# A change to a kernel

A Trainium2 kernel in raw Bass. Each change is traced through the code before it is run; then its result is given, and at the end why.

## The inputs

From the reference program:

~~~python
D_MODEL = 1024
BATCH = 1
SEQ = 1024
DEPTH = 1
DEC_BATCH = 8
DEC_SEQ = 1
PAST_LEN = 1024
PAGE_SIZE = 128
MIX_WIDTH = D_MODEL
HEAD_DIM = 64
CONV_A_WIDTH = MIX_WIDTH // 4
CONV_A_KERNEL = 31
H_DELTA = (3 * MIX_WIDTH) // (8 * HEAD_DIM)
H_FOX = (3 * MIX_WIDTH) // (8 * HEAD_DIM)
DELTA_WIDTH = H_DELTA * HEAD_DIM
FOX_WIDTH = H_FOX * HEAD_DIM
SHORT_CONV = 4
DELTA_CHUNK = 64
Q_BLOCK = 128
FORGET_BIAS_INIT = 2.0
D_FF = ((-(-8 * D_MODEL // 3) + 255) // 256) * 256
SPLITS = [
    CONV_A_WIDTH,
    2 * CONV_A_WIDTH,
    2 * CONV_A_WIDTH + 3 * DELTA_WIDTH,
    2 * CONV_A_WIDTH + 4 * DELTA_WIDTH,
    2 * CONV_A_WIDTH + 4 * DELTA_WIDTH + H_DELTA,
    2 * CONV_A_WIDTH + 4 * DELTA_WIDTH + 2 * H_DELTA,
    2 * CONV_A_WIDTH + 4 * DELTA_WIDTH + 2 * H_DELTA + 3 * FOX_WIDTH,
]
N_IN = SPLITS[-1] + H_FOX
kernel_name = 'hymba_conformer_gdn_fox_step'
~~~

The reference program's inputs, by name, type and shape:

~~~text
x_prompt: float32 [1, 1024, 1024]
x_sample: float32 [8, 1, 1024]
cache_k: float32 [1, 80, 128, 6, 64]
cache_v: float32 [1, 80, 128, 6, 64]
cache_logf: float32 [1, 80, 128, 6]
page_table: int32 [8, 8]
state_conv_a: float32 [1, 8, 30, 256]
state_conv_b: float32 [1, 8, 3, 1152]
state_delta: float32 [1, 8, 6, 64, 64]
w_in: float32 [1, 1024, 3218]
conv_a_w: float32 [1, 31, 256]
conv_a_b: float32 [1, 256]
ln_a_g: float32 [1, 256]
ln_a_b: float32 [1, 256]
conv_b_w: float32 [1, 4, 1152]
a_log: float32 [1, 6]
dt_bias: float32 [1, 6]
norm_b_g: float32 [1, 64]
f_bias: float32 [1, 6]
w_out: float32 [1, 1024, 1024]
g_pre_mix: float32 [1, 1024]
g_post_mix: float32 [1, 1024]
g_pre_ffn: float32 [1, 1024]
g_post_ffn: float32 [1, 1024]
w_gate: float32 [1, 1024, 2816]
w_up: float32 [1, 1024, 2816]
w_down: float32 [1, 2816, 1024]
~~~

## The kernel

This version passes the check below. Parts that the changes do not touch are left out, as marked.

~~~python
from contextlib import ExitStack
import concourse.bass as bass
import numpy as np
from concourse import mybir
F32 = mybir.dt.float32
F32R = mybir.dt.float32r
I32 = mybir.dt.int32
ALU = mybir.AluOpType
ACT = mybir.ActivationFunctionType
AX_X = mybir.AxisListType.X
P = 128
D = 1024
SEQ = 1024
NS = 8
T = SEQ + NS
KD = D // P
# ... lines 17 to 20 left out
HD = 64
H = 6
PAIRS = H // 2
DW = H * HD
# ... lines 25 to 29 left out
NC = SEQ // P
# ... lines 31 to 41 left out
T_A, T_GATE, T_QB, T_KB, T_VB, T_Z, T_QC, T_KC = 0, 2, 4, 7, 10, 13, 16, 19
# ... lines 43 to 52 left out
O_VTOK = O_CONST + 16640
O_PROJ = O_VTOK + 9 * NV * 4 + 24
O_H = O_PROJ + NPROJ * T * 4
O_W = O_H + 2 * KD * T * 4
O_END = 229344
COLS = KD * T * 4
# ... lines 59 to 72 left out
def semaphores(nc, ctx, *names):
    got = [nc.alloc_semaphore(n) for n in names]
    ctx.own.extend(got)
    return got
# ... lines 77 to 114 left out
    at = nc.alloc_sbuf_tensor_at
# ... lines 116 to 127 left out
    at = nc.alloc_sbuf_tensor_at
    far = O_H + COLS
    mid = O_PROJ + 2 * COLS
    m.o_first = (1, 2, 3, 0, 4, 5, 6, 7)
# ... lines 132 to 135 left out
    m.o_hi = at("mo_o_hi", [P, KD, D], F32R, offset=far)
    m.o_raw = [at(f"mo_o_raw{k}", [P, D], F32, offset=lo_at[k]) for k in range(KD)]
    m.o_lo = [at(f"mo_o_lo{k}", [P, D], F32R, offset=lo_at[k]) for k in range(KD)]
# ... lines 139 to 151 left out
class RowNorm:
    def __init__(self, nc, ctx, tag, off):
        at = nc.alloc_sbuf_tensor_at
        self.sums, self.mean, self.root, self.work = [
            at(f"{tag}_{t}", [P, NC + 1], F32, offset=off + n * 64) for n, t in enumerate(("sums", "mean", "root", "work"))]
        self.squared, self.with_eps, self.rooted, self.inverted, self.chain = semaphores(
            nc, ctx, *[f"{tag}_{n}" for n in ("squared", "with_eps", "rooted", "inverted", "chain")])
        self.steps = 0
    def square(self, act, src, junk, c, n):
        act.activation(junk, src, ACT.Square, accum_out=self.sums[0:n, c:c + 1]).then_inc(self.squared, 1)
# ... lines 162 to 185 left out
    def factor(self, c, n):
        return self.root[0:n, c:c + 1]
# ... lines 188 to 206 left out
        at = nc.alloc_sbuf_tensor_at
# ... lines 208 to 211 left out
def load_norm_rows(nc, m, h_hi, h_lo):
    with Phase(nc) as ctx:
        at = nc.alloc_sbuf_tensor_at
# ... lines 215 to 232 left out
        ps = ctx.enter_context(nc.psum_tensor("ps_rows", [P, 4, 512], F32))
        (ident_in, g_in, const_in, params_in, gate_cols_in, w_hi_cut, w_lo_cut, scaled, turned, hi_done, lo_done, multiplied, copied,
         cleared, cols_turned, cols_done, warm, next_cut) = semaphores(
# ... lines 236 to 238 left out
        x_in = semaphores(nc, ctx, *[f"x_in{n}" for n in range(4)])
        w_in = semaphores(nc, ctx, *[f"wv_in{k}" for k in range(KD)])
        w = m.w_in[0].rearrange("(k p) n -> p k n", p=P)
        with nc.Block() as block:
            @block.sync
            def _(sp):
# ... lines 245 to 250 left out
                sp.dma_start(g_rows[:], m.g_pre_mix[0:1, :].to_broadcast([P, D])).then_inc(g_in, 16)
# ... lines 252 to 292 left out
            def _(act):
                def square(c):
                    n = rows_of(c)
                    act.wait_ge(x_in[c % 4], 16 * (c // 4 + 1))
                    if c >= 3:
                        act.wait_ge(turned, c - 2)
                    norm.square(act, x[c % 4][0:n], xs[c % 3][0:n], c, n)
                    norm.take_root(act, c, c, n)
                def turn(c):
                    n = rows_of(c)
                    act.wait_ge(turned, c + 1)
                    act.copy(h_hi[:, :, tokens(c)], ps_t[c % 2][:, :, 0:n]).then_inc(hi_done, 1)
                def copy_rows(c):
# ... lines 306 to 309 left out
                    act.copy(m.vtok[0:n, c], ps[0:n, c % 4, 0:NV]).then_inc(copied, 1)
# ... lines 311 to 336 left out
            def _(dve):
# ... lines 338 to 346 left out
                def turn(c):
                    n = rows_of(c)
                    dve.wait_ge(hi_done, c + 1)
                    dve.tensor_tensor(h_lo[:, :, tokens(c)], ps_t[c % 2][:, :, 0:n], h_hi[:, :, tokens(c)].bitcast(F32),
                                      ALU.subtract).then_inc(lo_done, 1)
# ... lines 352 to 376 left out
            def _(pe):
                def turn(c):
                    n = rows_of(c)
                    pe.wait_ge(scaled, c + 1)
                    if c >= 2:
                        pe.wait_ge(lo_done, c - 1)
                    for k in range(KD):
                        last = pe.transpose(ps_t[c % 2][:, k, 0:n], xs[c % 3][0:n, k * P:(k + 1) * P], m.ident[0:n, 0:n])
                    last.then_inc(turned, 1)
# ... lines 386 to 415 left out
def project_and_convolve(nc, m, h_hi, h_lo, begun):
    with Phase(nc) as ctx:
        at = nc.alloc_sbuf_tensor_at
# ... lines 419 to 445 left out
        part = in_z("part", [P, NS])
# ... lines 447 to 480 left out
        main = [ctx.enter_context(nc.psum_tensor(f"pc_main{s}", [P, NG, 512], F32)) for s in range(2)]
        side = [ctx.enter_context(nc.psum_tensor(f"pc_side{s}", [P, 512], F32)) for s in range(2)]
        (w_hi, w_lo, multiplied, act_out, conv_links, b_conv, b_raw, silu_done, squared, u_done, zeroed, a_conv,
         a_samples, b_samples, states_in, sum_rooted, sum_inverted, a_squared, a_eps, a_rooted,
         a_inverted, a_centred, a_scaled, filled, emptied_dve, emptied_act, chain, stored, a_stored, b_stored) = semaphores(
# ... lines 486 to 490 left out
        k_stored = semaphores(nc, ctx, *[f"pc_k_stored{b0}" for b0 in range(2)])
        args, exps, ones, logs, gates_done, later_summed, own_done, k_own_stored, gates_stored, inv_hi, head_cut = semaphores(
            nc, ctx, *["gt_" + n for n in ("args", "exps", "ones", "logs", "done", "later_summed", "own_done", "k_own_stored", "stored", "inv_hi", "head_cut")])
        cum_exps, beta_exp_done = semaphores(nc, ctx, "gt_cum_exps", "gt_beta_exp")
# ... lines 495 to 537 left out
        with nc.Block() as block:
# ... lines 539 to 586 left out
            def _(pe):
                def fill(n):
# ... lines 589 to 663 left out
                    elif kind == "gates":
                        pe.wait_ge(gates_done, 1)
                        for k in range(2):
                            into = bank[:, k * NC * H:(k + 1) * NC * H].rearrange("p (c b i) -> p c b i", b=2, i=PAIRS)
# ... lines 668 to 676 left out
                    elif kind == "c_sum":
# ... lines 678 to 680 left out
                        for t0 in range(1, NC):
                            last = pe.matmul(c_of(t0), m.ones[:], logf[:, 0:NC - t0], start=False, stop=(t0 == NC - 1),
                                             skip_group_check=True)
# ... lines 684 to 856 left out
            def _(dve):
# ... lines 858 to 884 left out
                def conv(s):
                    j = s - CONV[0]
                    ps, tile = main[s % 2], m.proj[:, T_QB + j]
# ... lines 888 to 893 left out
                    dve.tensor_copy(raw_b[:, j], ps[:, 2, SEQ - KB + 1 - 2 * TG:TG]).then_inc(b_raw, 1)
# ... lines 895 to 1056 left out
def delta_rule(nc, m):
    with Phase(nc) as ctx:
        at = nc.alloc_sbuf_tensor_at
# ... lines 1060 to 1086 left out
        ps = ctx.enter_context(nc.psum_tensor("dl_ps", [P, 8, 512], F32))
        heads = lambda b: ps[:, b, 0:W].rearrange("p (n t) -> p n t", n=2 * PAIRS)
        stage = (4, 5)
        update, out = 6, 7
# ... lines 1091 to 1098 left out
        (state_zero, keep_ready, qd_ready, diff_added, gram_done, rows_done, uw_done, ws_done, s_done,
         o_done, q_spread, q_exp_done, decay_done, u_copied, w_copied, o_copied, q_copied,
         beta_decayed, lt_done, qk_done, ke_done, kd_done, vb_done, v_new_done, s_added, keys_used,
         first_masked, tt_init) = semaphores(nc, ctx, *["dl_" + n for n in names])
        slot_names = ("x_done", "tt_done", "x_copied", "t_added", "t_turned")
        x_done, tt_done, x_copied, t_added, t_turned = [
            semaphores(nc, ctx, *[f"dl_{n}{s}" for s in range(2)]) for n in slot_names]
        keys_in = semaphores(nc, ctx, *[f"dl_keys_in{p}" for p in range(3)])
        scored = semaphores(nc, ctx, *[f"dl_scored{p}" for p in range(3)])
# ... lines 1108 to 1113 left out
        with nc.Block() as block:
# ... lines 1115 to 1137 left out
            def _(act):
# ... lines 1139 to 1142 left out
                def copy_query(c):
# ... lines 1144 to 1146 left out
                    act.copy(q_rows[:], ps[:, 2 * (c % 2) + 1, 0:DW]).then_inc(q_copied, 1)
# ... lines 1148 to 1165 left out
                def copy_out(c):
                    act.wait_ge(o_done, 2 * c + 2)
                    act.copy(m.yT[:, 2:2 + PAIRS, c * P:(c + 1) * P].rearrange("p i (b t) -> p i b t", b=2),
                             ps[:, out, 0:W].rearrange("p (b i t) -> p i b t", b=2, i=PAIRS)).then_inc(o_copied, 1)
# ... lines 1170 to 1192 left out
            def _(pool):
# ... lines 1194 to 1203 left out
                def first_t(c):
                    turned = tt[c % 3][:, 1]
# ... lines 1206 to 1208 left out
                    pool.tensor_tensor(turned, lt[c % 3][:], over_n(m.levels[:, 0]), ALU.mult).then_inc(first_masked, 1)
                    pool.wait_ge(first_masked, c + 1)
                    pool.tensor_tensor(turned, turned, over_n(m.eye64[:]), ALU.add).then_inc(tt_init, 1)
# ... lines 1212 to 1246 left out
            def _(dve):
# ... lines 1248 to 1271 left out
                def new_values(c, b):
# ... lines 1273 to 1277 left out
                    part = ps[:, update, 0:PAIRS * HD].rearrange("p (i d) -> p i d", i=PAIRS)
                    dve.tensor_tensor(v_new[:], u[:, b * PAIRS:(b + 1) * PAIRS], part, ALU.add).then_inc(v_new_done, 1)
# ... lines 1280 to 1364 left out
            def _(pe):
# ... lines 1366 to 1392 left out
                def gram(c):
# ... lines 1394 to 1399 left out
                    for n, e in pair_up:
                        i = n % PAIRS
                        into = ps[half(e), stage[n // PAIRS], i * P:(i + 1) * P].rearrange("p (k t) -> p k t", k=2)
# ... lines 1403 to 1428 left out
                def from_state(c, b):
# ... lines 1430 to 1442 left out
                    for i in range(PAIRS):
                        for e in range(2):
                            pe.matmul(heads(out)[half(e), b * PAIRS + i], m.state[half(e), i],
                                      qd[c % 4][half(e), b * PAIRS + i], start=(i == 0), stop=False,
                                      skip_group_check=True)
                def from_values(c, b):
# ... lines 1449 to 1454 left out
                    for i in range(PAIRS):
                        for e in range(2):
                            last = pe.matmul(heads(out)[half(e), b * PAIRS + i], v_new[half(e), i],
                                             qk[c % 4][half(e), b * PAIRS + i], start=False, stop=True,
                                             skip_group_check=True)
# ... lines 1460 to 1495 left out
def attend(nc, m):
    with Phase(nc) as ctx:
        at = nc.alloc_sbuf_tensor_at
# ... lines 1499 to 1544 left out
        ps = ctx.enter_context(nc.psum_tensor("at_ps", [P, 8, 512], F32))
# ... lines 1546 to 1551 left out
        wide = lambda g: slice(g * 512, (g + 1) * 512)
        (s_done, masked, maxed, exp_done, filled, emptied_dve, emptied_act, pv_done, y_done, rows_set, sample_mixed,
         qkv_copied, inv_done) = semaphores(
# ... lines 1555 to 1557 left out
        (states_in, ab_ready, keys_ready, logf_added, peaked, diag_done, shifted, p_done, den_summed, dx_used, decayed,
         stored, squared, small_ready, rooted, inverted, hl_zeroed, hi_done, chain, topped, den_chain, gated) = semaphores(
# ... lines 1560 to 1563 left out
        values_in = semaphores(nc, ctx, *[f"as_values_in{s}" for s in range(3)])
        bias_in = [m.first_bias_in] + semaphores(nc, ctx, "at_bias_in1", "at_bias_in2")
# ... lines 1566 to 1628 left out
        with nc.Block() as block:
# ... lines 1630 to 1665 left out
            def _(pool):
# ... lines 1667 to 1675 left out
                def beside(what):
# ... lines 1677 to 1684 left out
                    elif what[0] == "norm":
                        i, g = what[1:]
                        wait_emptied(pool, what)
                        part = m.yT[:, 2 + i, wide(g)]
                        pool.tensor_tensor(part, part, m.proj[:, T_Z + i, wide(g)], ALU.mult).then_inc(gated, 1)
                    elif what[0] == "norm_last":
                        wait_emptied(pool, what)
                        part = m.yT[:, 2:2 + PAIRS, SEQ:T]
                        pool.tensor_tensor(part, part, m.proj[:, T_Z:T_Z + PAIRS, SEQ:T], ALU.mult).then_inc(gated, 1)
# ... lines 1694 to 1710 left out
            def _(pe):
# ... lines 1712 to 1723 left out
                def fill(n):
# ... lines 1725 to 1751 left out
                    elif kind == "dx":
# ... lines 1753 to 1757 left out
                        for c in range(2):
                            b = 2 * k + c
                            into = bank[:, c * DW // 2:(c + 1) * DW // 2].rearrange("p (i d) -> p i d", i=PAIRS)
# ... lines 1761 to 1812 left out
                    elif kind == "values":
# ... lines 1814 to 1816 left out
                        for g in range(NPAGE):
                            for c, b in enumerate(GROUPS[s]):
                                last = pe.matmul(bank[c * 32:c * 32 + H, 0:DW], m.fs_p[:, b, g],
                                                 sample_values[c][:, g], start=(g == 0), stop=(g == NPAGE - 1),
                                                 skip_group_check=True)
# ... lines 1822 to 1826 left out
                def values(u):
# ... lines 1828 to 1832 left out
                    for b in range(i + 1):
                        for e in range(2):
                            last = pe.matmul(out[half(e)], m.vtok[:, b, j * P + e * HD:j * P + (e + 1) * HD],
                                             pt[u % 2][:, e * (i + 1) + b], start=(b == 0), stop=(b == i),
                                             skip_group_check=True)
# ... lines 1838 to 1851 left out
            def turned(eng, copy, n):
# ... lines 1853 to 1860 left out
            def _(act):
# ... lines 1862 to 1866 left out
                def empty(n):
                    what, bank = items[n], bank_of(n)
                    kind = what[0]
                    if kind == "turn":
                        turned(act, act.copy, n).then_inc(emptied_act, 1)
# ... lines 1872 to 1906 left out
                def beside(what):
# ... lines 1908 to 1911 left out
                    elif what[0] == "square":
                        act.wait_ge(qkv_copied, 1)
                        act.activation(sq[:, what[1]], m.yT[:, 2 + what[1], 0:SEQ], ACT.Square).then_inc(squared, 1)
                    elif what == ("o", 1):
                        wait_emptied(act, what)
                        act.wait_ge(p_done, 2)
                        act.activation(sq_last[:], m.yT[:, 2:2 + PAIRS, last_chunk], ACT.Square).then_inc(squared, 1)
# ... lines 1919 to 1928 left out
                for u in range(U):
# ... lines 1930 to 1941 left out
                    if u == U - 4:
                        k = m.o_first[0]
                        act.wait_ge(m.o_in[k], 16)
                        act.copy(m.o_hi[:, k], m.o_raw[k][:]).then_inc(m.o_hi_cut, 1)
            @block.vector
            def _(dve):
# ... lines 1948 to 1958 left out
                def finish(u):
                    j, i = units[u]
                    dve.wait_ge(pv_done, u + 1)
                    dve.tensor_copy(m.yT[:, 5 + j, i * P:(i + 1) * P], out).then_inc(y_done, 1)
                def mix_samples():
                    mixed = Chain(dve, sample_mixed)
# ... lines 1965 to 1974 left out
                def empty(n):
                    what, bank = items[n], bank_of(n)
                    kind = what[0]
                    if kind == "turn":
                        turned(dve, dve.tensor_copy, n).then_inc(emptied_dve, 1)
# ... lines 1980 to 1985 left out
                    elif kind == "top":
                        dve.tensor_tensor(m.fs_s[:], m.fs_s[:], bank[:, 0:N].rearrange("p (b h) -> p b h", b=NS).unsqueeze(
                            2).broadcast_to([P, NS, NPAGE, H]), ALU.subtract).then_inc(shifted, 1)
# ... lines 1989 to 2003 left out
                    elif kind == "sums":
                        i = what[1]
                        if i < PAIRS:
                            into = small[:, 0, 0:NC * H].rearrange("p (c h) -> p c h", h=H)[:, :, 2 * i:2 * i + 2]
                            sums = bank[:, 0:2 * NC].rearrange("p (c e) -> p c e", e=2)
                        else:
                            into, sums = small[:, 0, NC * H:], bank[:, 0:H]
                        dve.tensor_scalar(into, sums, 1.0 / HD, RMS_EPS, ALU.mult, ALU.add).then_inc(small_ready, 1)
# ... lines 2012 to 2022 left out
                    elif kind == "fin":
                        j, g = what[1:]
                        dve.wait_ge(y_done, NC * j + HALF * (2 - g))
                        part = m.yT[:, 5 + j, wide(g)]
                        dve.tensor_tensor(part, part, bank, ALU.mult).then_inc(emptied_dve, 1)
                    elif kind == "norm":
                        i, g = what[1:]
                        part = m.yT[:, 2 + i, wide(g)]
                        dve.scalar_tensor_tensor(out=part, in0=part, scalar=m.cols_b[:, NORM_B_G:NORM_B_G + 1], in1=bank,
                                                 op0=ALU.mult, op1=ALU.mult).then_inc(emptied_dve, 1)
                    else:
                        part = m.yT[:, 2:2 + PAIRS, SEQ:T]
                        dve.scalar_tensor_tensor(out=part, in0=part, scalar=m.cols_b[:, NORM_B_G:NORM_B_G + 1],
# ... lines 2036 to 2058 left out
                for u in range(U):
# ... lines 2060 to 2070 left out
                    if u == U - 3:
                        k = m.o_first[0]
                        dve.wait_ge(m.o_hi_cut, 1)
                        dve.tensor_tensor(m.o_lo[k][:], m.o_raw[k][:], m.o_hi[:, k].bitcast(F32), ALU.subtract).then_inc(
                            m.o_lo_cut, 1)
                finish(U - 1)
                for n in last_items:
                    empty(n)
def mix_and_feed(nc, m):
# ... lines 2080 to 2086 stand in the diff
        tokens_at = lambda p: tokens(chunk_at[p])
        group = lambda g: slice(g * TG, (g + 1) * TG)
        pairs = NF // 2
        TH = T // 2
        TQ = TH // 2
# ... lines 2092 to 2094 left out
        near, next_to, mid, far = O_PROJ, O_PROJ + COLS, O_PROJ + 2 * COLS, O_H + COLS
        x = [at(f"mo_x{s}", [P, D], F32, offset=O_VTOK + s * 4096) for s in range(2)]
        mix_g = at("mo_mix_g", [P, D], F32, offset=O_VTOK + 8192)
        post = RowNorm(nc, ctx, "mo_post", O_VTOK + 12288)
        pre = RowNorm(nc, ctx, "mo_pre", O_VTOK + 12288 + 256)
        end = RowNorm(nc, ctx, "ff_end", O_VTOK + 12288 + 512)
# ... lines 2101 to 2106 stand in the diff
        low, high = slice(0, KH), slice(KH, KD)
        first, second = slice(0, TH), slice(TH, T)
        own_hi = at("h2_own_hi", [P, KD, TH], F32R, offset=next_to)
        own_lo = at("h2_own_lo", [P, KD, TH], F32R, offset=next_to + 2 * BLOCK)
        t1_hi, t3_hi, t4_hi, b22_hi, t2_hi, t2_lo = [
            at(f"h2_{n}", [P, KH, TH], F32R, offset=far + k * BLOCK)
            for k, n in enumerate(("t1_hi", "t3_hi", "t4_hi", "b22_hi", "t2_hi", "t2_lo"))]
# ... lines 2114 to 2117 left out
        raw = [at(f"ff_raw{s}", [P, 2, KD, P], F32, offset=o) for s, o in enumerate((O_CONST + 512, near + 8 * STAT))]
        w_hi = [at(f"ff_w_hi{s}", [P, KH, P], F32R, offset=near + 2 * s * STAT) for s in range(4)]
        w_lo = [at(f"ff_w_lo{s}", [P, KH, P], F32R, offset=near + (2 * s + 1) * STAT) for s in range(4)]
        off = near + 8 * STAT + 8192
# ... lines 2122 to 2145 left out
        a22_at = places(far + 15 * 2048, 1) + places(near, 10)
        blocks = [[at(f"ff_a{n}_{k}", [P, KH * P], F32, offset=o) for k, o in enumerate(offsets)]
                  for n, offsets in ((11, a11_at), (12, a12_at), (21, a21_at), (22, a22_at))]
        a11, a12, a21, a22 = blocks
        last_hi = [at(f"ff_last_hi{k}", [P, KH * P], F32R, offset=o) for k, o in enumerate(a11_at)]
        last_lo = [at(f"ff_last_lo{k}", [P, KH * P], F32R, offset=o) for k, o in enumerate(a22_at)]
        p_at = [m_at[2], m_at[3], m_at[0], m_at[1], s_at[2], s_at[3], s_at[0], s_at[1]]
        p_hi = [at(f"ff_p_hi{s}", [P, 260], F32R, offset=o) for s, o in enumerate(p_at)]
        p_raw = [at(f"ff_p_raw{s}", [P, 260], F32, offset=o + 2048) for s, o in enumerate(p_at)]
        p_lo = [at(f"ff_p_lo{s}", [P, 260], F32R, offset=o + 2048) for s, o in enumerate(p_at)]
        acc = at("ff_acc", [P, KD, T], F32, offset=O_H)
        x1_at = [near + (10 + 2 * n) * 2048 for n in range(3)] + [mid + n * 4096 for n in range(4)] + [
            far + 6 * BLOCK + n * 4096 for n in range(2)]
        x1 = [at(f"ff_x1_{c}", [P, D], F32, offset=x1_at[c]) for c in range(tiles)]
        scaled_rows = [at(f"ff_scaled{s}", [P, D], F32, offset=a21_at[2 * s]) for s in range(4)]
        junk = [at(f"ff_junk{s}", [P, D], F32, offset=o) for s, o in enumerate((a21_at[8], O_VTOK))]
        ff_g = at("ff_g", [P, D], F32, offset=O_VTOK + 4096)
        ps = ctx.enter_context(nc.psum_tensor("mf_ps", [P, 8, 512], F32))
        bank = lambda b: ps[:, b]
# ... lines 2165 to 2170 stand in the diff
        tasks = [(0, 1), (1, 1), (0, 2), (1, 2)] + [(u, n) for u in range(2) for n in (6, 7, 5, 4, 3)] + [
            (u, n) for u in range(2, NF) for n in (1, 6, 2, 7, 5, 4, 3)]
        place = {task: q for q, task in enumerate(tasks)}
        Q = len(tasks)
        BANKS = {1: 0, 2: 0, 6: 2, 7: 4, 4: 4, 5: 6, 3: 6}
        banks_of = lambda u, n: slice(6, 8) if u == 1 and n in (1, 2) else slice(BANKS[n], BANKS[n] + 2)
        in_ps = lambda u, n: ps[:, banks_of(u, n), 0:TQ]
# ... lines 2178 to 2191 left out
        columns_of = lambda j: (slice(256, TH), slice(0, 256))[pass_of(j)]
# ... lines 2193 to 2200 left out
        in_banks = lambda n: ps[:, 2 * n:2 * n + 2, 0:TQ]
# ... lines 2202 to 2206 left out
        known = [slice(0, 252), slice(252, 380)]
        tail = slice(380, TH)
        early = slice(0, 380)
        other = lambda j: slice(TH + j.start, TH + j.stop)
        (mix_g_in, ff_g_in, y_hi_cut, y_lo_cut, mixed, scaled, x1_done, h_done, turned, h2_done,
         own_hi_cut, own_lo_cut, t13_done, tail_done, t2_done, t4_done, moving_hi, moving_lo, b22_lo_cut) = semaphores(
            nc, ctx, *["mo_" + n for n in (
# ... lines 2214 to 2219 stand in the diff
         c12_done, gated, hidden, step_hi, step_lo, down_done, added, end_turned, end_scaled, sums_set, summed_pool,
         summed_dve, stored, t_summed, t_stored, s3_done, s2_done, s1_sum_done, s4_done, last_hi_cut, last_lo_cut, copied,
         u3_summed, c22_summed) = semaphores(
             nc, ctx, *["ff_" + n for n in (
# ... lines 2224 to 2228 left out
        w_in = semaphores(nc, ctx, "ff_w_in0", "ff_w_in1")
        hid_stored = semaphores(nc, ctx, "ff_hid_stored0", "ff_hid_stored1")
        step_in = semaphores(nc, ctx, *[f"ff_step_in{s}" for s in range(4)])
        block_in = semaphores(nc, ctx, *[f"ff_block_in{s}" for s in range(8)])
        pass_in = semaphores(nc, ctx, *[f"ff_pass_in{s}" for s in range(8)])
        x1_in = semaphores(nc, ctx, *[f"ff_x1_in{c}" for c in range(tiles)])
# ... lines 2235 to 2253 left out
        with nc.Block() as block:
            @block.sync
            def _(sp):
                def load_x(p):
                    c = chunk_at[p]
# ... lines 2259 to 2266 left out
                def store_hidden(i):
                    sp.wait_ge(c11_hidden, i + 1)
                    sp.wait_ge(hidden, 3 * (i + 1))
                    for n, (f, a) in enumerate(((0, 0), (1, 0), (1, 1))):
# ... lines 2271 to 2298 left out
                sp.dma_start(mix_g[:], m.g_post_mix[0:1, :].to_broadcast([P, D])).then_inc(mix_g_in, 16)
# ... lines 2300 to 2303 left out
                for p in range(tiles):
                    sp.wait_ge(x1_done, p + 1)
                    sp.dma_start(m.x1_dram[tokens_at(p)], x[p % 2][0:rows_at(p)]).then_inc(x1_stored[p % 2], 16)
# ... lines 2307 to 2328 left out
                for j in range(2, STEPS):
# ... lines 2330 to 2336 left out
                    elif j == 45:
                        sp.dma_start(ff_g[:], m.g_post_ffn[0:1, :].to_broadcast([P, D])).then_inc(ff_g_in, 16)
# ... lines 2339 to 2341 left out
                for t, c in enumerate(end_order):
                    out = m.o_y_p[0, c * P:(c + 1) * P] if c < NC else m.o_y_s[:, 0]
                    if t == LAST_TWO[1]:
                        for part in range(2):
                            cols = slice(part * 512, (part + 1) * 512)
                            sp.wait_ge(summed_dve, 2 + part)
# ... lines 2348 to 2357 left out
            def _(pool):
# ... lines 2359 to 2394 left out
                pool.wait_ge(mixed, tiles)
# ... lines 2396 to 2399 left out
                for u in range(NF):
# ... lines 2401 to 2403 left out
                    if u % 2 == 1:
                        i = u // 2
                        for n, (done, f, a) in enumerate(((c22_done, 1, 1), (c21_done, 1, 0), (c12_done, 0, 1))):
                            pool.wait_ge(done, u + 1)
                            pool.wait_ge(gated, 3 * i + n + 1)
                            part = hid[i % 2][:, f, a]
                            pool.tensor_tensor(part, part, rest[n][:], ALU.mult).then_inc(hidden, 1)
# ... lines 2411 to 2422 left out
                for t, c in enumerate(end_order):
# ... lines 2424 to 2426 left out
                        pool.wait_ge(end_scaled, t + 1)
                        pool.tensor_tensor(x1[c][0:n], x1[c][0:n], scaled_rows[t % 4][0:n], ALU.add).then_inc(summed_pool, 1)
            @block.scalar
            def _(act):
                def cut_y(p):
# ... lines 2432 to 2437 stand in the diff
                    cols = slice(c * P, min((c + 1) * P, TH))
                    act.wait_ge(h2_done, p + 1)
                    act.copy(own_hi[:, :, cols], h2[:, :, cols]).then_inc(own_hi_cut, 1)
                def cut_w(q):
                    u, n = tasks[q]
# ... lines 2443 to 2460 left out
                def gate_rest(u, n):
                    done, f, a = ((c22_done, 1, 1), (c21_done, 1, 0), (c12_done, 0, 1))[n]
                    act.wait_ge(done, u + 1)
                    part = hid[u // 2 % 2][:, f, a]
                    act.activation(part, part, ACT.Silu).then_inc(gated, 1)
# ... lines 2466 to 2488 left out
                def square(t):
                    n = rows_of(end_order[t])
                    act.wait_ge(end_turned, t + 1)
                    if t >= 2:
                        act.wait_ge(end.squared, t - 1)
                    end.square(act, ps[0:n, end_banks(t)], halves(junk[t % 2][0:n]), end_order[t], n)
# ... lines 2495 to 2498 left out
                for k in m.o_first[1:]:
                    act.wait_ge(o_in[k], 16)
                    act.copy(o_hi[:, k], o_raw[k][:]).then_inc(o_hi_cut, 1)
                cut_y(1)
# ... lines 2503 to 2509 stand in the diff
                    if p == tiles - 1:
                        keep_first(0)
                    act.wait_ge(x1_done, p + 1)
                    pre.square(act, x[p % 2][0:n], buf[p % 2][0:n], p, n)
                    pre.take_root(act, p, p, n)
                    if p == tiles - 1:
                        keep_first(1)
# ... lines 2517 to 2523 stand in the diff
                act.wait_ge(t2_done, 1)
                act.wait_ge(mixed, tiles)
                moving_part(t2_hi[:, :, early], t2[:, :, early])
                act.wait_ge(t13_done, 4)
# ... lines 2528 to 2559 left out
                for j in range(STEPS):
# ... lines 2561 to 2572 left out
                    if j in turned_after:
                        square(turned_after[j])
                    if j in stats_after:
                        take_root(stats_after[j])
                square(7)
                square(8)
                take_root(4)
            @block.vector
            def _(dve):
# ... lines 2582 to 2587 stand in the diff
                    n = rows_at(p)
                    dve.wait_ge(turned, p + 1)
                    dve.tensor_tensor(h2[:, :, tokens_at(p)], columns(turn_banks(p))[:, :, 0:n],
                                      g2.unsqueeze(2).broadcast_to([P, KD, n]), ALU.mult).then_inc(h2_done, 1)
# ... lines 2592 to 2598 stand in the diff
                    dve.wait_ge(w_hi_cut, q + 1)
                    dve.tensor_tensor(w_lo[q % 4][:], stationary(*tasks[q]), w_hi[q % 4][:].bitcast(F32),
                                      ALU.subtract).then_inc(w_lo_cut, 1)
                def moving_part(count, to, src, hi):
                    dve.wait_ge(moving_hi, count)
# ... lines 2604 to 2618 left out
                def hide_first(u):
# ... lines 2620 to 2622 left out
                    part = hid[i % 2][:, 0, 0]
                    dve.tensor_tensor(part, part, in_ps(u, 2), ALU.mult).then_inc(c11_hidden, 1)
# ... lines 2625 to 2673 left out
                def subtract_out(j, n):
                    part = c21(n)[:, columns_of(j)]
                    dve.wait_ge(down_done, 4 * j + n + 1)
                    dve.wait_ge(c22_summed, n + 1)
                    dve.tensor_tensor(part, part, ps[:, n, 0:width_of(j)], ALU.subtract).then_inc(added, 1)
# ... lines 2679 to 2695 left out
                def scale(t):
# ... lines 2697 to 2700 left out
                    dve.scalar_tensor_tensor(out=halves(scaled_rows[t % 4][0:n]), in0=ps[0:n, end_banks(t)],
                                             scalar=end.factor(c, n), in1=halves(ff_g[0:n]), op0=ALU.mult,
                                             op1=ALU.mult).then_inc(end_scaled, 1)
                def weigh(t):
                    dve.wait_ge(end.squared, t + 1)
                    dve.wait_ge(summed_pool, t - 3)
                    dve.tensor_tensor(halves(scaled_rows[t % 4][:]), ps[:, end_banks(t)], halves(ff_g[:]),
                                      ALU.mult).then_inc(end_scaled, 1)
                def sum_rows(t, cols):
# ... lines 2710 to 2712 left out
                    dve.scalar_tensor_tensor(out=x1[c][:, cols], in0=scaled_rows[t % 4][:, cols], scalar=end.factor(c, P),
# ... lines 2714 to 2723 left out
                for n, k in enumerate(m.o_first[1:], 1):
                    dve.wait_ge(o_hi_cut, n + 1)
                    dve.tensor_tensor(o_lo[k][:], o_raw[k][:], o_hi[:, k].bitcast(F32), ALU.subtract).then_inc(o_lo_cut, 1)
                cut_y(1)
# ... lines 2728 to 2749 stand in the diff
                dve.wait_ge(mixed, tiles)
                dve.tensor_tensor(t2[:, :, early], h2[:, high, other(early)], h2[:, low, early], ALU.subtract).then_inc(
                    t2_done, 1)
                cut_w(4)
                turn(tiles - 1)
# ... lines 2755 to 2819 left out
                sum_rows(LAST_TWO[0], slice(0, D))
                for part in range(2):
                    sum_rows(LAST_TWO[1], slice(part * 512, (part + 1) * 512))
            @block.tensor
            def _(pe):
                def mix(p):
                    n = rows_at(p)
                    pe.wait_ge(y_lo_cut, p + 1)
# ... lines 2828 to 2833 stand in the diff
                        hi, lo = y_hi[p % 2][:, k, 0:n], y_lo[:, k, tokens_at(p)]
                        for i, (a, b) in enumerate(((hi, o_hi[:, k]), (hi, o_lo[k][:]), (lo, o_hi[:, k]))):
                            for s in range(2):
                                part = slice(s * 512, (s + 1) * 512)
                                last = pe.matmul(into[:, part], a, b[:, part], start=(step == 0 and i == 0),
                                                 stop=(step == KD - 1 and i == 2))
                    last.then_inc(mixed, 1)
                def turn(p):
                    n = rows_at(p)
                    pe.wait_ge(h_done, p + 1)
                    if p == tiles - 1:
                        pe.wait_ge(h2_done, p)
                    elif p >= 2:
                        pe.wait_ge(h2_done, p - 1)
                    for k in range(KD):
                        last = pe.transpose(columns(turn_banks(p))[:, k, 0:n], buf[p % 2][0:n, k * P:(k + 1) * P],
                                            m.ident[0:n, 0:n])
                    last.then_inc(turned, 1)
# ... lines 2852 to 2886 left out
                def product(q):
# ... lines 2888 to 2890 left out
                    into, (hi, lo) = in_ps(u, n), moving[n]
                    fresh, final = n in (1, 6, 7, 5), n not in (1, 7, 5)
                    if u == 0 and n in (6, 7, 5, 4):
                        for g in range(2):
                            pe.wait_ge(moving_lo, 2 * (6, 7, 5, 4).index(n) + g + 1)
                            for k in range(KH):
                                for i, (a, b) in enumerate(((w_hi, hi), (w_hi, lo), (w_lo, hi))):
                                    last = pe.matmul(into[:, g], a[q % 4][:, k], b[:, k, g * TQ:(g + 1) * TQ],
                                                     start=(fresh and k == 0 and i == 0), stop=(k == KH - 1 and i == 2),
                                                     skip_group_check=True)
                        last.then_inc(multiplied, 1)
                        return
                    for k in range(KH):
                        for i, (a, b) in enumerate(((w_hi, hi), (w_hi, lo), (w_lo, hi))):
                            for g in range(2):
                                last = pe.matmul(into[:, g], a[q % 4][:, k], b[:, k, g * TQ:(g + 1) * TQ],
                                                 start=(fresh and k == 0 and i == 0), stop=(k == KH - 1 and i == 2),
                                                 skip_group_check=True)
# ... lines 2909 to 2922 left out
                def wide_step(j):
                    k, s = j % pairs, j % 4
                    pe.wait_ge(step_lo, parts(j))
                    for n in range(KH):
                        if k == 0:
                            wait_out(j, n)
                        for r, (w, h) in enumerate(((s_hi, m_hi), (s_hi, m_lo), (s_lo, m_hi))):
                            for g in range(2):
                                last = pe.matmul(ps[:, 2 * n + g, 0:TQ], w[s][:, n * P:(n + 1) * P],
                                                 h[s][:, g * TQ:(g + 1) * TQ], start=(k == 0 and r == 0),
                                                 stop=(k == pairs - 1 and r == 2), skip_group_check=True)
                        last.then_inc(down_done, 1)
                def pass_step(j):
# ... lines 2936 to 2938 left out
                    for n in range(KH):
                        if k == 0:
                            wait_out(j, n)
                        for r, (w, h) in enumerate(((last_hi, p_hi), (last_hi, p_lo), (last_lo, p_hi))):
                            last = pe.matmul(ps[:, n, 0:width], w[k][:, n * P:(n + 1) * P], h[q][:, 0:width],
                                             start=(k == 0 and r == 0), stop=(k == pairs - 1 and r == 2),
                                             skip_group_check=True)
                        last.then_inc(down_done, 1)
                def end_turn(t):
# ... lines 2948 to 2957 left out
                        pe.wait_ge(end_scaled, t - 1)
                    for k in range(KD):
                        last = pe.transpose(ps[0:n, end_banks(t)].rearrange("p b n -> p (b n)")[:, k * P:(k + 1) * P],
                                            acc[:, k, tokens(c)], m.ident[:])
# ... lines 2962 to 2968 stand in the diff
                turn(tiles - 1)
                product(3)
                for q in range(4, Q):
                    product(q)
# ... lines 2973 to 2980 left out
def program(nc, m):
    at = nc.alloc_sbuf_tensor_at
    m.x1_dram = nc.dram_tensor("x1_rows", [T, D], F32).ap()
# ... lines 2984 to 3000 left out
    m.yT = at("yT", [P, KD, T], F32, offset=O_H)
# ... lines 3002 to 3043 left out
_OUTS = [(1, SEQ, D), (NS, 1, D), (1, 1, SEQ, H, HD), (1, 1, SEQ, H, HD), (1, 1, SEQ, H), (1, 1, KA - 1, CA),
# ... lines 3045 to 3067 left out
~~~

## The check

Each version is built for the chip and then run in the instruction-level simulator with its race detector on. The run must end, and the outputs must be finite and agree with the reference within bounds. A version can fail by a data race, a semaphore race, a deadlock, NaN or inf, wrong values, a read of memory that it has not written, or a refusal by the build. The simulator fills memory that was never written with NaN and refuses most reads of bytes that still belong to an earlier tile. The race detector takes semaphore waits and drains, with what follows from them, as order. Queue order serves between TensorE's matmuls and transposes, except in the row-tile case below; on another engine it does not order a compute instruction's write after an earlier compute instruction's read, whatever the distance. It also counts as data races, when nothing orders them, two engines on one PSUM bank and 32-partition quadrant, reads included; two matmuls from different row tiles of one tiling mode into one bank and quadrant; and two Pool instructions in which different Q7 cores both read or both write the same 16 partitions, the cores being counted from each operand's start partition. A wait on an engine's compute instruction covers its earlier compute instructions. Most reads of SBUF or PSUM bytes last written under another tensor's name are refused, padding included.

## Change 1, to the kernel above

~~~diff
--- before.py
+++ after.py
@@ -2080,7 +2080,9 @@
     with Phase(nc) as ctx:
         at = nc.alloc_sbuf_tensor_at
         tiles = NC + 1
-        chunk_at = (NC,) + tuple(range(NC))
+        chunk_at = (0, NC) + tuple(range(1, NC))
+        SAMPLE = 1
+        PACK = 32
         rows_of = lambda c: P if c < NC else NS
         tokens = lambda c: slice(c * P, c * P + rows_of(c))
         rows_at = lambda p: rows_of(chunk_at[p])
@@ -2101,6 +2103,7 @@
         y_hi = [at(f"mo_y_hi{s}", [P, KD, P], F32R, offset=mid + s * 4096) for s in range(2)]
         buf = [at(f"mo_buf{s}", [P, D], F32, offset=mid + 8192 + s * 4096) for s in range(2)]
         y_lo = at("mo_y_lo", [P, KD, T], F32R, offset=O_H)
+        sample_rows = at("mo_sample_rows", [NS, D], F32, offset=near)
         h2 = at("h2", [P, KD, T], F32, offset=O_H)
         h2_lo = at("h2_lo", [P, KD, T], F32R, offset=O_H)
         o_hi, o_raw, o_lo, o_in, o_hi_cut, o_lo_cut = m.o_hi, m.o_raw, m.o_lo, m.o_in, m.o_hi_cut, m.o_lo_cut
@@ -2165,6 +2168,7 @@
         rows_banks = lambda p: slice(2, 4) if p % 2 == 0 else slice(0, 2)
         turn_banks = lambda p: slice(6, 8) if p % 2 == 0 and p < tiles - 1 else slice(4, 6)
         wide = lambda b, n: ps[0:n, b].rearrange("p b n -> p (b n)")
+        rows_of_product = lambda p: sample_rows[:] if p == SAMPLE else wide(rows_banks(p), P)
         halves = lambda t: t.rearrange("p (a n) -> p a n", a=2)
         columns = lambda b: ps[:, b].rearrange("p b (k t) -> p (b k) t", k=4)
         end_banks = lambda t: slice(4 + 2 * (t % 2), 6 + 2 * (t % 2)) if t < 7 else slice(2 * t - 14, 2 * t - 12)
@@ -2214,6 +2218,8 @@
                 "mix_g_in", "ff_g_in", "y_hi_cut", "y_lo_cut", "mixed", "scaled", "x1_done",
                 "h_done", "turned", "h2_done", "own_hi_cut", "own_lo_cut", "t13_done", "tail_done", "t2_done", "t4_done",
                 "moving_hi", "moving_lo", "b22_lo_cut")])
+        sample_low, sample_sum = semaphores(nc, ctx, "mo_sample_low", "mo_sample_sum")
+        own_turn = lambda p: 0 if p == 2 else p - 1
         x_in = semaphores(nc, ctx, *[f"mo_x_in{s}" for s in range(2)])
         x1_stored = semaphores(nc, ctx, *[f"mo_x1_stored{s}" for s in range(2)])
         (sum_ready, w_hi_cut, w_lo_cut, multiplied, s1_done, u2_done, u3_done, c11_gated, c11_hidden, c22_done, c21_done,
@@ -2432,6 +2438,11 @@
                     n = rows_at(p)
                     if p >= 2:
                         act.wait_ge(mixed, p - 1)
+                    if p == SAMPLE:
+                        act.copy(y_hi[p % 2][:, :, 0:PACK].rearrange("p k (r n) -> p k r n", n=NS),
+                                 m.yT[:, :, tokens_at(p)].unsqueeze(2).broadcast_to([P, KD, PACK // NS, NS])).then_inc(
+                                     y_hi_cut, 1)
+                        return
                     act.copy(y_hi[p % 2][:, :, 0:n], m.yT[:, :, tokens_at(p)]).then_inc(y_hi_cut, 1)
                 def cut_own(p):
                     c = chunk_at[p]
@@ -2503,7 +2514,11 @@
                 for p in range(tiles):
                     n = rows_at(p)
                     act.wait_ge(mixed, p + 1)
-                    post.square(act, wide(rows_banks(p), n), buf[p % 2][0:n], p, n)
+                    if p == SAMPLE:
+                        act.copy(sample_rows[:], ps[PACK:PACK + NS, rows_banks(p)].rearrange("p b n -> p (b n)")).then_inc(
+                            sample_low, 1)
+                        act.wait_ge(sample_sum, 1)
+                    post.square(act, rows_of_product(p), buf[p % 2][0:n], p, n)
                     post.take_root(act, p, p, n)
                     if p + 2 < tiles:
                         cut_y(p + 2)
@@ -2517,7 +2532,7 @@
                     act.wait_ge(pre.inverted, p + 1)
                     act.mul(buf[p % 2][0:n], x[p % 2][0:n], pre.factor(p, n)).then_inc(h_done, 1)
                     if 2 <= p <= 6:
-                        cut_own(p - 1)
+                        cut_own(own_turn(p))
                     if p in (4, 5, 6, 7):
                         cut_w(p - 4)
                 cut_w(4)
@@ -2582,6 +2597,10 @@
                 def cut_y(p):
                     n = rows_at(p)
                     dve.wait_ge(y_hi_cut, p + 1)
+                    if p == SAMPLE:
+                        dve.tensor_tensor(y_hi[p % 2][:, :, PACK:PACK + NS], m.yT[:, :, tokens_at(p)],
+                                          y_hi[p % 2][:, :, 0:NS].bitcast(F32), ALU.subtract).then_inc(y_lo_cut, 1)
+                        return
                     dve.tensor_tensor(y_lo[:, :, tokens_at(p)], m.yT[:, :, tokens_at(p)], y_hi[p % 2][:, :, 0:n].bitcast(F32),
                                       ALU.subtract).then_inc(y_lo_cut, 1)
                 def turn(p):
@@ -2592,7 +2611,7 @@
                 def cut_own(p):
                     c = chunk_at[p]
                     cols = slice(c * P, min((c + 1) * P, TH))
-                    dve.wait_ge(own_hi_cut, p)
+                    dve.wait_ge(own_hi_cut, max(1, p))
                     dve.tensor_tensor(own_lo[:, :, cols], h2[:, :, cols], own_hi[:, :, cols].bitcast(F32),
                                       ALU.subtract).then_inc(own_lo_cut, 1)
                 def cut_w(q):
@@ -2728,22 +2747,28 @@
                 dve.wait_ge(mix_g_in, 16)
                 for p in range(tiles):
                     n = rows_at(p)
+                    if p == SAMPLE:
+                        dve.wait_ge(sample_low, 1)
+                        dve.tensor_tensor(sample_rows[:], sample_rows[:], wide(rows_banks(p), n), ALU.add).then_inc(
+                            sample_sum, 1)
                     post.take_mean(dve, p, n)
                     post.invert(dve, p, p, n)
                     dve.wait_ge(post.inverted, p + 1)
-                    dve.scalar_tensor_tensor(out=buf[p % 2][0:n], in0=wide(rows_banks(p), n), scalar=post.factor(p, n),
+                    dve.scalar_tensor_tensor(out=buf[p % 2][0:n], in0=rows_of_product(p), scalar=post.factor(p, n),
                                              in1=mix_g[0:n], op0=ALU.mult, op1=ALU.mult).then_inc(scaled, 1)
                     dve.wait_ge(scaled, p + 1)
                     dve.wait_ge(x_in[p % 2], 16 * (p // 2 + 1))
                     dve.tensor_tensor(x[p % 2][0:n], x[p % 2][0:n], buf[p % 2][0:n], ALU.add).then_inc(x1_done, 1)
-                    if p >= 1:
+                    if p == 2:
+                        turn(0)
+                    if p >= 2:
                         turn(p - 1)
                     if p + 2 < tiles:
                         cut_y(p + 2)
                     pre.take_mean(dve, p, n)
                     pre.invert(dve, p, p, n)
                     if 2 <= p <= 6:
-                        cut_own(p - 1)
+                        cut_own(own_turn(p))
                     if p in (4, 5, 6, 7):
                         cut_w(p - 4)
                 dve.wait_ge(t13_done, 3)
@@ -2828,6 +2853,19 @@
                     if p >= 2:
                         pe.wait_ge(scaled, p - 1)
                     into = wide(rows_banks(p), n)
+                    if p == SAMPLE:
+                        both = wide(rows_banks(p), PACK + NS)
+                        for step, k in enumerate(m.o_first):
+                            for s in range(2):
+                                part = slice(s * 512, (s + 1) * 512)
+                                pe.matmul(both[:, part], y_hi[p % 2][:, k, 0:PACK + NS], o_hi[:, k, part], start=(step == 0),
+                                          stop=(step == KD - 1), skip_group_check=True)
+                            for s in range(2):
+                                part = slice(s * 512, (s + 1) * 512)
+                                last = pe.matmul(into[:, part], y_hi[p % 2][:, k, 0:n], o_lo[k][:, part], start=False,
+                                                 stop=(step == KD - 1), skip_group_check=True)
+                        last.then_inc(mixed, 1)
+                        return
                     for step, k in enumerate(m.o_first):
                         if p == 0:
                             pe.wait_ge(o_lo_cut, step + 1)
@@ -2962,7 +3000,9 @@
                     last.then_inc(end_turned, 1)
                 for p in range(tiles):
                     mix(p)
-                    if p >= 1:
+                    if p == 2:
+                        turn(0)
+                    if p >= 2:
                         turn(p - 1)
                 for q in range(3):
                     product(q)
~~~

### Trace

1. The hunks in order.
   - `chunk_at` becomes `(0, 8, 1, ..., 7)`, with `SAMPLE = 1`, `PACK = 32`.
   - New buffer `sample_rows` [8, 1024] F32 at `near`, bytes 0 to 4095 of `O_PROJ`.
   - `rows_of_product` picks `sample_rows` or the PSUM rows.
   - New semaphores `sample_low`, `sample_sum`, and a new lambda `own_turn`.
   - ACT `cut_y(1)` writes four copies of 8 tokens to `y_hi[1]` columns 0:32.
   - ACT loop copies PSUM partitions 32:40, banks 0 and 1, then waits for `sample_sum`.
   - ACT `cut_own(own_turn(p))`.
   - DVE `cut_y(1)` puts the low part in columns 32:40.
   - DVE `cut_own` waits with `max(1, p)`.
   - DVE loop adds the two row groups, and does turns 0 and 1 at p = 2.
   - PE `mix(1)` is a packed product.
   - PE loop does turns 0 and 1 after `mix(2)`.

2. Chunk order. Old positions p = 0..8 held chunks 8, 0, 1, ..., 7; the new ones hold 0, 8, 1, ..., 7. Chunks 1 to 7 keep their positions. `rows_at(1)` = 8 and `tokens_at(1)` = 1024:1032. Banks for p = 1 are 0 and 1, and `turn_banks` gives 6,7 for p = 0 and 4,5 for p = 1. `x_in` counts go by position, and `load_x` indexes `chunk_at[p]`; the rest of it is left out.

3. Packed operand. The ACT copy has shape [128, 8, 4, 8] on both sides: a partition dimension and three free ones. DVE then waits `y_hi_cut` 2 and writes columns 32:40, while reading 0:8 of the same tile; the columns are disjoint. PE waits `y_lo_cut` 2, which follows both writers, and reads 0:40. Every column read was written under the name `y_hi[1]`.

4. Packed product. `both` is `ps[0:40, 0:2]`, so step 0 with `start=True` clears quadrants 0 and 1 of bank 0, then of bank 1, each once. Do the later `into` products on partitions 0:8 lose anything? They use `start=False` and come after the bits are set, so they add; the Trainium skill's PSUM page gives that rule per bank and quadrant. Rows 0:8 end as hi·hi + hi·lo, rows 32:40 as lo·hi. The sum is the old three-term product. All contractions use 128 rows, so there is no second row tile.

5. Reading it out. ACT waits `mixed` 2, copies partitions 32:40 to `sample_rows` and raises `sample_low`. DVE waits for it and adds `ps[0:8]`: one PSUM and one SBUF input, legal. ACT then waits `sample_sum` 1 before `post.square`. DVE raises `sample_sum` without needing ACT's later work, so no cycle. `mix(3)` reuses banks 0 and 1 after `pe.wait_ge(scaled, p - 1)` = 2, which comes after both reads.

6. Space at `near`. `w_hi[0]` and `w_lo[0]` take the same 4096 bytes at `cut_w(0)`, p = 4. ACT has by then waited `x1_done` 5, which is behind DVE's last read of `sample_rows` at p = 1. `o_lo` is read until `mix(8)`, after `w_hi[0]` is written, so in the passing kernel it cannot lie there. The left-out lines could hold another early user; nothing printed shows one.

7. `cut_own`. At p = 2 ACT runs `cut_own(0)` and waits `h2_done` 1; DVE's `turn(0)` comes at the same trip before its own `cut_own(0)`, which waits `own_hi_cut` 1. At p = 3, `cut_own(2)` waits `h2_done` 3, supplied by turns 0, 1, 2; DVE waits `own_hi_cut` 2, and two have been made. At p = 6, `cut_own(5)` takes columns 512:516, and DVE waits 5 with five made. The counts agree.

8. Moved turns and `buf`. The PE queue was mix0, mix1, turn0, mix2, turn1, mix3. It is now mix0, mix1, mix2, turn0, turn1, mix3, turn2. `turn(0)` reads `buf[0]` through `pe.transpose(..., buf[p % 2][0:n, ...])`. Who overwrites `buf[0]` next, and what holds that writer back?

9. The next writer is ACT at p = 2: `act.wait_ge(mixed, p + 1)`, that is 3, then `post.square(act, rows_of_product(p), buf[p % 2][0:n], p, n)`, which writes its squares to `buf[0]` as junk output. `RowNorm.square` holds only the activation. Formerly `mixed` 3 came from `mix(2)`, behind turn0 in the queue, so it covered the transposes. Now `mix(2)` raises `mixed` to 3 before turn0 is issued.

10. Could another wait close this? From `h_done` 1 on, ACT's printed waits are `mixed` 2, `sample_sum` 1, those of `cut_y(3)` (`mixed` 2), `x1_done` 2, `pre.inverted` 2 and `mixed` 3. The first `h2_done` wait is in `cut_own(0)`, after the squares. The sources of those counts on DVE at p = 1 no longer include a turn, since `if p >= 1` became `if p >= 2`. `take_root` bodies are left out, but turn0 follows mix2 on PE, and mix2 needs only `y_lo_cut` 3 and `scaled` 1. In the other direction, PE's `turn(0)` waits only `h_done` 1, with no `h2_done` wait for p = 0. So the read and the write of `buf[0]` are unordered.

11. The same holds for DVE, which at p = 2 writes `buf[0]` in its `scalar_tensor_tensor` before its own `turn(0)` waits `turned` 1. It also needs ACT's squares of trip 2 first. If the overwrite arrives early, chunk 0 of `h2` would be transposed from junk, giving wrong values too.

12. Other turns. `turn(1)` reads `buf[1]`; ACT overwrites it at p = 3 after `mixed` 4, from `mix(3)`, which is behind turn1. That one is covered, and so are later trips. PSUM banks 6,7 for `turn(2)` wait `h2_done` 1. Both fine.

13. Weighing. The packed sample product looks sound. The fault is the transpose of `buf[0]` by TensorE against ScalarE's square output at p = 2. No wait orders them on any schedule, so the race detector should report it. Wrong values are a possible result of the same fault, and rank behind it. The forecast is a data race.

Verdict before the run: it fails with a data race (chance of passing: 3 in 100).

### Result

The version failed with a data race.

~~~text
RaceCondition: Single-core race (core 0)
WRITE(mo_buf0_11519) without proper synchronization with prior op READ(mo_buf0_11519) which is PE instruction #4816, but this WRITE is only synchronized with PE instructions through #4815.
Prior Instruction I-15697 :  PE Matmult wait:S[mo_h_done]>=1 out=[dt.float32@mf_ps_set+3072:[[4096, 128], [1, 128]]] in=[dt.float32@ident_51_set:[[128, 128], [1, 128]], dt.float32@mo_buf0_11519_set:[[1024, 128], [1, 128]]] start_tensor_calc=True stop_tensor_calc=True is_transpose=True tile_size=(128, 128) tile_position=(0, 0) 
Current Instruction I-12659 : ACT Activation wait:S[mo_mixed]>=3 out=[dt.float32@mo_buf0_11519_set:[[1024, 128], [1, 1024]], dt.float32@mo_post_sums_11505_set+2:[[9, 128], [1, 1]]] in=[dt.float32@mf_ps_set+1024:[[4096, 128], [1, 1024]], 0, 1, 0] func=ActivationFunctionType.Square  update:S[mo_post_squared]++1
~~~

## Trying a fix

Step 9 found it: the PE read of `mo_buf0`, waiting `mo_h_done` 1, is `turn(0)`; the ACT Square, waiting `mo_mixed` 3, is trip 2. Instruction 4816 follows the covered 4815. ACT needs `turned` 1; waiting there keeps PE's new order and covers DVE's write through ACT.

~~~diff
--- before.py
+++ after.py
@@ -2519,4 +2519,6 @@
                             sample_low, 1)
                         act.wait_ge(sample_sum, 1)
+                    if p == 2:
+                        act.wait_ge(turned, 1)
                     post.square(act, rows_of_product(p), buf[p % 2][0:n], p, n)
                     post.take_root(act, p, p, n)
~~~

The first `turned` increment ends `turn(0)`, so ACT's squares follow all its reads of `buf[0]`. No cycle shows: `turn(0)` needs `h_done` 1 from trip 0 and PE past `mix(2)`, which needs `y_lo_cut` 3 and `scaled` 1. `turn(1)` stays covered by `mixed` 4. The remaining risk is a second fault around `sample_rows` or the new chunk order in left-out lines. A pass is likely. Chance of passing: 86 in 100.

The patched version passed the check.

The patched version passed in the simulator and was not run on a chip. The wait for `turned` 1 cures the fault: the transposes of `turn(0)` end before ScalarE's squares start. It gives up the overlap of those squares with `turn(0)` and keeps the packed product and TensorE's new order. That VectorE's write is covered "through ACT" likely rests on left-out `RowNorm` lines; the pass agrees with it.

## Why change 1 failed

The deciding rule comes from the check: a wait on an engine's compute instruction covers that engine's earlier compute instructions, and not its later ones. In the passing kernel TensorE issued `turn(0)` before `mix(2)`, so ScalarE's wait on `mixed` protected the transposes' reads as well.

A chip is exposed too: the Trainium skill's architecture page says engines synchronize only through semaphores and calls unsynced access a real hazard. Junk could be transposed into `h2` (not run).

The trace in hindsight. The forecast was right. Steps 8 to 10 decided it, and they hold.

Step 11's second unordered writer, VectorE's `scalar_tensor_tensor` at p = 2, is not in the message, which names one pair. The patched version adds no wait on VectorE; by step 11 that write also needs ScalarE's squares of trip 2, and these now follow the wait for `turned` 1.

The patched version keeps the packed product and turn order, so its pass bears out steps 3 to 7 and 12 for the simulator. Steps 2 and 6 touched left-out lines (`load_x`, early users of `near`); the pass gives no sign of a fault there. Step 10 left the `take_root` bodies unread; there the message of the failing run, not the pass, shows that nothing in them orders the pair.

To carry over. When a change moves an instruction later in one engine's queue, list each wait on semaphores raised by the instructions it now follows, and check whether another engine's overwrite of its inputs, or another engine's access to what it writes, relied on that wait, junk outputs of `accum_out` activations included.
